# A change to a kernel

A Trainium2 kernel in raw Bass. Each change is traced through the code before it is run; then its result is given, and at the end why.

## The inputs

From the reference program:

~~~python
D_MODEL = 1024
BATCH = 1
SEQ = 256
DEPTH = 1
HEAD_DIM = 64
FOX_HEADS = 8
DIFF_HEADS = 4
FOX_WIDTH = FOX_HEADS * HEAD_DIM
DIFF_WIDTH = DIFF_HEADS * 2 * HEAD_DIM
MIX_WIDTH = FOX_WIDTH + DIFF_WIDTH
IN_WIDTH = 3 * FOX_WIDTH + FOX_HEADS + 3 * DIFF_WIDTH
D_FF = ((8 * D_MODEL // 3 + 255) // 256) * 256
BLOCK_Q = 128
EPS = 1e-6
PLE_DIM = 256
SGU_CHUNK = 128
SGU_GROUPS = 8
SGU_WIDTH = D_MODEL
SGU_GROUP_DIM = SGU_WIDTH // SGU_GROUPS
ATT_HEADS = 16
ATT_WIDTH = ATT_HEADS * HEAD_DIM
MOBA_BLOCK = 256
MOBA_TOPK = 3
Q_CHUNK = 64
REL_BUCKETS = 32
REL_MAX_DIST = 1024
D_FF_2 = 4 * D_MODEL
SPLITS = (SGU_WIDTH, SGU_WIDTH, ATT_WIDTH, ATT_WIDTH, ATT_WIDTH, D_MODEL, D_MODEL)
IN_COLS = sum(SPLITS)
_gather_blocks = jax.vmap(jax.vmap(lambda blocks, idx: blocks[idx]))
_drawn_inputs = setup_inputs
def setup_inputs(seed=0):
    out = dict(first_inputs(seed))
    for name, value in second_inputs(seed + 1).items():
        if name != "x":
            out[name + "_2"] = value
    return out
def setup_inputs(seed=0):
    import zlib
    import numpy as np
    out = dict(_drawn_inputs(seed))
    spreads = {}
    factors = {'ln1_g': 8.0,
     'ln2_g': 8.0,
     'b_f': 8.0,
     'fox_qk_g': 8.0,
     'diff_qk_g': 8.0,
     'diff_lam': 3.128,
     'diff_norm_g': 25.732,
     'ln_v_g_2': 41.912,
     'ln_v_b_2': 64.0,
     'norm_ple_g_2': 200.0,
     'norm_mix_g_2': 8.0,
     'b_sgu_spatial_2': 8.0,
     'rel_bias_2': 27.093,
     'norm_ffn_g_2': 8.0,
     'p_2': 8.0,
     'w_ple_gate_2': 8.0,
     'w_ple_proj_2': 8.0}
    for name, (base, spread) in spreads.items():
        noise = np.random.default_rng([zlib.crc32(name.encode()), seed]).standard_normal(out[name].shape)
        drawn = base * np.exp(spread * noise) if base else spread * noise
        out[name] = __import__('jax').numpy.asarray(drawn.astype(out[name].dtype))
    for name, factor in factors.items():
        out[name] = (out[name] * factor).astype(out[name].dtype)
    return out
~~~

## The kernel

This version passes the check below. Parts that the changes do not touch are left out, as marked.

~~~python
from contextlib import ExitStack
from math import exp as _exp
import numpy as np
import concourse.bass as bass
from concourse import mybir
F32 = mybir.dt.float32
F32R = mybir.dt.float32r
ALU = mybir.AluOpType
ACT = mybir.ActivationFunctionType
AX = mybir.AxisListType.X
P = 128
D = 1024
S = 256
TB = S // P
KC = D // P
HD = 64
FOX, DIFF, MOBA = 8, 4, 16
GATE = HD + FOX
W = 512
DFF = 2816
DFF2 = 4096
EPS = 1e-6
MASKED = -1e30
BUCKETS = 32
LAM_INIT = 0.8 - 0.6 * _exp(0.0)
SKEW = 384
RAW, SPL = 5, 3
STAGE = 19820
C_ID, C_MASK, C_ALIBI, C_HOT = 0, 128, 384, 1408
C_ALL = C_HOT + SKEW
V_LN1, V_B1, V_LN2, V_MIX, V_FFN, V_PLE, V_BS, V_QK, V_DN = 0, 8, 24, 32, 40, 48, 56, 64, 68
V_ALL = 69
V_EARLY = V_LN2
V_C = V_ALL + 3
PAIRS = FOX // 2 + DIFF + MOBA // 2
FOX_P, DIFF_P = FOX // 2, DIFF
BETWEEN = {"fox": (2, 0, 1, 1, 1), 3: (1, 0, 1, 1, 1), "diff": (1, 0, 1, 0, 1), 7: (1, 0, 0, 0, 1),
           "moba": (2, 0, 1, 0, 1), 8: (2, 0, 1, 0, 0), 15: (2, 1, 1, 0, 1)}
def kind_of(u):
    return "fox" if u < FOX_P else "diff" if u < FOX_P + DIFF_P else "moba"
def plan():
    tiles, slabs, order = [], [], []
    def tile(name, n, chunks, operand, width=W):
        tiles.append(dict(name=name, n=n, K=chunks, operand=operand, width=width))
        return len(tiles) - 1
    def slab(T, weight, col, k0, chunks=4, width=W):
        s = len(slabs)
        slabs.append(dict(weight=weight, row=k0 * P, chunks=chunks, col=col, cols=width))
        return [("piece", dict(T=T, k=k0 + j, slab=s, off=j * width, first=j == 0, last=j == chunks - 1))
                for j in range(chunks)]
    def whole(name, n, weight, col, operand, width=W):
        T = tile(name, n, KC, operand, width)
        return slab(T, weight, col, 0, 4, width) + slab(T, weight, col, 4, 4, width) + [("evac", T)]
    def long(name, n, weight, operand, chunks):
        T = tile(name, n, chunks, operand)
        out = []
        for k0 in range(0, chunks, 4):
            out += slab(T, weight, n * W, k0, min(4, chunks - k0))
        return out + [("evac", T)]
    def halves(name, weight, col, operand, ahead, between, after=()):
        Ts = [tile(name, n, KC, operand) for n in range(2)]
        out = slab(Ts[0], weight, col, 0) + ahead + slab(Ts[1], weight, col + W, 0) + between
        for n, T in enumerate(Ts):
            out += slab(T, weight, col + n * W, 4) + [("evac", T)] + (after[n] if after else [])
        return out
    def insert(items, *at):
        out = list(items)
        for pos, steps in sorted(at, reverse=True, key=lambda x: x[0]):
            out[pos:pos] = steps
        return out
    def attention(us, filler, late=()):
        filler = list(filler)
        def fill(n):
            out = []
            while n > 0 and filler:
                it = filler.pop(0)
                out.append(it)
                n -= it[0] in ("piece", "ada")
            while filler and filler[0][0] not in ("piece", "ada"):
                out.append(filler.pop(0))
            return out
        out = []
        for u in us:
            moba, c = kind_of(u) == "moba", BETWEEN.get(u, BETWEEN[kind_of(u)])
            out += [("probs", u)]
            if u != us[-1]:
                out += [("scores", u + 1)]
            if moba and u != us[0]:
                out += [("back", u - 1)]
            out += fill(c[0]) + [("probsT", (u, 0))] + ([("probsT", (u, 1))] if moba else [])
            if u != us[-1]:
                out += [("exp", u + 1)]
            out += fill(c[1])
            if u + 2 <= us[-1]:
                out += [("heads", u + 2)]
            out += fill(c[2])
            if kind_of(u) == "fox":
                out += [("probsT", (u, 1))] + fill(c[3])
            out += [("values", u)] + fill(c[4])
            if u == FOX_P + 2:
                out += [("diffnorm", 0)]
            if u == FOX_P + 3:
                out += [("diffnorm", 1)] + turns("diff", 0, (0,))
        late = filler + list(late)
        if moba:
            out += late[:3] + [("back", us[-1])]
            late = late[3:]
        return out + late
    def turns(kind, n, pairs):
        return [("turn", (kind, n, h)) for h in pairs]
    def parts(kind, n, pairs):
        return [("part", (kind, n, h)) for h in pairs]
    ada = [("ada", j) for j in range(3 * KC)]
    fox = [tile("fox", n, KC, "h") for n in range(3)]
    def rows(j):
        return [("chunk", j), ("rows", j)]
    early = [("split", None)]
    order += [("cond", 0), ("chunk", 0), ("sums0", 0), ("norm", 0), ("rows", 0), ("early", 0), ("xT", 0), ("col", 0), *early,
              ("part0", 0)]
    for j in range(KC):
        slabs.append(dict(weight="w_in", row=j * P, chunks=1, col=0, cols=3 * W))
        step = [("piece", dict(T=fox[n], k=j, slab=j, off=n * W, first=n == 0, last=n == 2)) for n in range(3)]
        if j < KC - 1:
            order += rows(j + 1) + step[:1] + [("xT", j + 1), ("col", j + 1), *early, ("part0", j + 1)]
            order += step[1:]
            order += {KC - 3: [("setup", 0)], KC - 2: [("relbias", 0)]}.get(j, [])
        else:
            order += step[:1] + [("evac", fox[0])] + early + step[1:2] + [("evac", fox[1]), ("vectors", 0)]
            order += step[2:] + [("evac", fox[2])]
    order += early + [("lam", 0), ("fgate", 0), ("unit", 0), ("logf", 0), ("unit", 1)]
    tail = []
    for n in range(3):
        tail += whole("diff", n, "w_in", 3 * W + FOX + n * W, "h")
    tail = insert(tail, (4, early), (6, [("heads", 0)]), (9, early + [("scores", 0), ("heads", 1), ("exp", 0)]),
                  (11, [("unit", 2)]), (20, [("unit", 3)]), *[(20 + j, [ada[8 + j]]) for j in range(6)])
    wo = [tile("w_out", n, KC, "mix") for n in range(2)]
    fill = slab(wo[0], "w_out", 0, 0) + slab(wo[1], "w_out", W, 0)
    tail += insert(fill, *[(2 * j, [ada[14 + j]] + ([("grow", 0)] if j == 2 else [])) for j in range(4)])
    ahead = tail.index(("unit", 2))
    order += tail[:ahead]
    tail = tail[ahead:]
    order += attention(list(range(FOX_P + DIFF_P)), tail, ada[18:20])
    order += ada[20:22] + turns("diff", 0, (1,)) + insert(slab(wo[0], "w_out", 0, 4), (2, [("mod", 1)])) + [("evac", wo[0])]
    order += insert(slab(wo[1], "w_out", W, 4), (1, [("sums", (1, 0))])) + [("evac", wo[1]), ("sums", (1, 1))] + ada[22:24]
    order += [("norm", 1), ("first", 0), ("mod", 2), ("first", 1)]
    order += turns("norm", 1, (0, 1)) + parts("norm", 1, (0, 1)) + [("first", 2), ("first", 3)]
    order += turns("norm", 1, (2, 3)) + [("split", None)] + parts("norm", 1, (2, 3))
    late = []
    for n in range((DFF + W - 1) // W):
        width = min(W, DFF - n * W)
        now = whole("gate", n, "w_gate", n * W, "h", width) + whole("up", n, "w_up", n * W, "h", width)
        order += insert(now, (4, late))
        late = turns("hid", n, range(width // 256))
    order += insert(long("down", 0, "w_down", "hid", DFF // P), (4, late), (8, [("grow", 1)]))
    order += insert(long("down", 1, "w_down", "hid", DFF // P), (6, [("sums", (2, 0)), *turns("norm", 2, (0, 1))]))
    order += [("sums", (2, 1)), ("norm", 2)]
    order += halves("v", "w_in_2", D, "h", turns("norm", 2, (2, 3)), [], [[("spatial", 0)], []])
    order += [("layernorm", 0)]
    for n in (0, 1):
        order += whole("u", n, "w_in_2", n * W, "h")
    for j, name in enumerate(("q", "k", "vatt")):
        for n in (0, 1):
            now = whole(name, n, "w_in_2", 2 * D + j * D + n * W, "h")
            if (j, n) == (2, 1):
                m = FOX_P + DIFF_P
                now = insert(now, (0, [("heads", m)]), (3, [("scores", m), ("heads", m + 1), ("exp", m)]))
            order += now
            if (j, n) == (0, 1):
                order += [("sgu", 0), ("sgu", 1)]
    gates = []
    for n in (0, 1):
        for j, name in enumerate(("ga", "gb")):
            gates += whole(name, n, "w_in_2", 5 * D + j * D + n * W, "h")
    wo = [tile("w_out2", n, KC, "h") for n in range(2)]
    gates = insert(gates, (len(gates) - 7, [("merge", 0)]), (len(gates) - 5, turns("merge", 0, (0, 1))))
    most = slab(wo[0], "w_out_2", 0, 0) + slab(wo[1], "w_out_2", W, 0)
    order += attention(list(range(FOX_P + DIFF_P, PAIRS)), gates, most[:3])
    order += [("merge", 1)] + most[3:6] + turns("merge", 1, (0, 1)) + most[6:]
    order += slab(wo[0], "w_out_2", 0, 4) + [("evac", wo[0])]
    order += insert(slab(wo[1], "w_out_2", W, 4), (2, [("sums", (3, 0)), *turns("norm", 3, (0, 1))]))
    order += [("evac", wo[1]), ("sums", (3, 1)), ("norm", 3)]
    order += halves("ff1", "w_ff1_2", 0, "h", turns("norm", 3, (2, 3)), [])
    turns2 = [turns("hid2", n, (0, 1)) for n in range(DFF2 // W)]
    for n in range(2, DFF2 // W):
        now = whole("ff1", n, "w_ff1_2", n * W, "h")
        order += insert(now, (4, turns2[n - 1] if n > 2 else turns2[0] + turns2[1]))
    order += insert(long("ff2", 0, "w_ff2_2", "hid", DFF2 // P), (4, turns2[-1]), (10, [("pT", 0)]))
    order += insert(long("ff2", 1, "w_ff2_2", "hid", DFF2 // P), (6, [("sums", (4, 0)), *turns("norm", 4, (0, 1))]))
    for n in (0, 1):
        order += long("ple_proj", n, "w_ple_proj_2", "p", 2) + [[("sums", (4, 1)), ("norm", 4)], []][n]
# ... lines 191 to 212 left out
TILES, SLABS, ORDER, TURNS = plan()
assert [p["slab"] for kind, p in ORDER if kind == "piece" and p["first"]] == list(range(len(SLABS)))
LAST_SLAB = {p["T"]: p["slab"] for kind, p in ORDER if kind == "piece"}
STREAM = [it for it in ORDER if it[0] in ("split", "ada", "chunk")]
STREAM_AT = {it: n for n, it in enumerate(STREAM)}
def transfers(it):
    return 2 if it[0] == "chunk" else 1
def spread(ap, n):
    return bass.AP(tensor=ap.tensor, offset=ap.offset, ap=[list(d) for d in ap.ap] + [[0, n]])
def backwards(ap):
    d = [list(x) for x in ap.ap]
    step, n = d[-1]
    return bass.AP(tensor=ap.tensor, offset=ap.offset + step * (n - 1), ap=d[:-1] + [[-step, n]])
def twice(ap):
    d = [list(d) for d in ap.ap]
    return bass.AP(tensor=ap.tensor, offset=ap.offset, ap=[d[0], [0, TB], d[1]])
def slabs_before(step, operand):
    n = 0
    for it in ORDER:
        if it == step:
            return n
        if it[0] == "piece" and it[1]["last"] and TILES[it[1]["T"]]["operand"] == operand:
            n = it[1]["slab"] + 1
    raise ValueError(step)
def turned_head(u, i):
    k = kind_of(u)
    if k == "fox":
        return 2 * u + i
    if k == "diff":
        return FOX + u - FOX_P
    return FOX + DIFF + 2 * (u - FOX_P - DIFF_P) + i
def pair_of_turned(j):
    if j < FOX:
        return j // 2
    if j < FOX + DIFF:
        return FOX_P + j - FOX
    return FOX_P + DIFF_P + (j - FOX - DIFF) // 2
def build(nc, A, out):
    ctx = ExitStack()
    with ctx:
        def sem(name):
            return ctx.enter_context(nc.semaphore(name))
        def sb(name, shape, dt=F32, where=None):
            return (where or ctx).enter_context(nc.sbuf_tensor(name, shape, dt))
        PS = ctx.enter_context(nc.psum_tensor("PS", [P, 8, W], F32))
        skew = nc.dram_tensor("skew_dram", [MOBA, SKEW], F32, kind="Internal")
        g_dram = nc.dram_tensor("g_dram", [2, D], F32, kind="Internal")
# ... lines 260 to 268 left out
        gg.close()
        alibi = sb("alibi", [P, DIFF, 2 * P], F32, g)
        AB = sb("AB", [P, 4, KC], F32, g)
        wfg = tok1[:, 5].rearrange("p t w -> p (t w)")[:, 0:KC * GATE].rearrange("p (k h) -> p k h", k=KC)
# ... lines 273 to 279 left out
        hrs = sb("hrs", [P, 4, TB * 8], F32, g)
        dss = sb("dss", [P, TB * DIFF], F32, g)
        drs = sb("drs", [P, TB * DIFF], F32, g)
        od = tok1[:, 1]
        g1row = tok1[:, 0].rearrange("p t w -> p (t w)")
# ... lines 285 to 295 left out
        _ = sb("setup_space", [P, 1472], F32, gg)
# ... lines 297 to 299 left out
        _ = sb("relrow_space", [P, 1024], F32, gg)
# ... lines 301 to 340 left out
        _ = sb("stage_space", [P, STAGE])
# ... lines 342 to 352 left out
        lam = sb("lam", [P, 6])
# ... lines 354 to 387 left out
        part_lo = sem("part_lo")
        sums0_made = sem("sums0_made")
        gate_w_in = sem("gate_w_in")
        alibi_in = sem("alibi_in")
# ... lines 392 to 494 left out
        def slab_view(t, slot, s):
            m = SLABS[s]
            return t[:, slot, 0:m["chunks"] * m["cols"]]
        def home(s):
            return s % SPL
        def split_view(t, s):
            return t[:, home(s), 0:SLABS[s]["chunks"] * SLABS[s]["cols"]]
        def slabs_under(s):
            return max(0, s - SPL + 1)
        def landed(eng, it):
            n = STREAM_AT[it]
            eng.wait_ge(raw_in[n % RAW], 16 * sum(transfers(STREAM[m]) for m in range(n % RAW, n + 1, RAW)))
            return n % RAW
        def bank0(T):
            return 2 * T if T < 3 else 2 * ((T - 3) % 2)
        def tile_under(T):
            return T - 3 if T < 5 else T - 2
        def tile_ps(T):
            return PS[:, bank0(T):bank0(T) + TB, 0:TILES[T]["width"]]
        def complete(eng, T):
            if T < 2:
                eng.wait_ge(first_done, T + 1)
            else:
                eng.wait_ge(gemm_done, LAST_SLAB[T] + 1)
        def by_rows(T):
            return TILES[T]["name"] in ("w_out", "ple") and TILES[T]["n"] == 1
        def rows_complete(eng, T, t):
            if by_rows(T) and t == 0:
                eng.wait_ge(rows_done, 1 if TILES[T]["name"] == "w_out" else 2)
            else:
                complete(eng, T)
# ... lines 526 to 539 left out
        def turn_bank(q):
            return 4 + (q % 4 if q >= 2 else q % 2)
        def chunk_bank(j):
            return 6 + j % 2
        def row_of(j):
            return mod[:, 0, j % 2 * 256:(j % 2 + 1) * 256]
# ... lines 546 to 559 left out
        def is_affine(key):
            return key[0] == "norm" and key[1] == 1
        def affine(key):
            h = 2 * (key[2] % 2)
            return affb[:, h:h + 2, :]
        def gain_of(key, c):
            kind, n, h = key
            if kind == "norm" and n >= 2:
                v = (V_MIX, V_FFN, V_PLE)[n - 2] + 2 * h + c
                return col[:, v:v + 1]
            if kind == "diff":
                return col[:, V_ALL + 2:V_ALL + 3]
            return 0.5 if kind == "merge" else None
        def heads_of(u):
            k = kind_of(u)
            if k == "moba":
                c = (u - FOX_P - DIFF_P) * P
                return tok2[:, 0, :, c:c + P], tok2[:, 1, :, c:c + P], 0.125, 1.0, (tok2_in, 4)
            j = 0 if k == "fox" else 3
            c = (u if k == "fox" else u - FOX_P) * P
            gq, gk = (V_ALL, V_QK + 1) if k == "fox" else (V_ALL + 1, V_QK + 3)
            return (tok1[:, j, :, c:c + P], tok1[:, j + 1, :, c:c + P],
                    col[:, gq:gq + 1], col[:, gk:gk + 1], (qk_ready, 2 if k == "fox" else 4))
        def scores_sb(u):
            return (sc2 if kind_of(u) == "moba" else sc1)[:, u % 2]
        def probs_T(u):
            return pt2 if kind_of(u) == "moba" else pt1
        def heads_bank(u):
            return 7 if kind_of(u) == "moba" else 4
        def probs_bank(u, n):
            return (4, 6)[n] if kind_of(u) == "moba" else 6
        def squares_of(n, t, h):
            if n in (3, 4):
                return mod[:, t, :]
            return (None, xnb, xnb, None, None, fin)[n][:, t, h * W:(h + 1) * W]
        NSETUP = 6
        NROWS = 10
        QB = ((0, P), (P, 3 * P))
# ... lines 598 to 649 left out
        def _(pe):
            reader = {}
            def take(*banks):
                for b in banks:
                    for s, v in reader.pop(b, ()):
                        pe.wait_ge(s, v)
            def products(out_ap, pairs):
                for n, (a, b) in enumerate(pairs):
                    last = pe.matmul(out_ap, a, b, start=(n == 0), stop=(n == len(pairs) - 1))
                return last
            def operand_ready(T, k):
                name = TILES[T]["operand"]
                if name == "mix":
                    if k < 4:
                        pe.wait_ge(mix_lo, k + 1)
                    else:
                        pe.wait_ge(turn_lo, TURNS[("diff", 0, (k - 4) // 2)] + 1)
                elif TILES[T]["name"] in ("fox", "diff"):
                    pe.wait_ge(part_lo, k + 1)
                elif name == "p":
                    pe.wait_ge(p_lo, 1)
# ... lines 671 to 679 left out
            def operand(T, k, t):
                name = TILES[T]["operand"]
                big = hidT1 if TILES[T]["K"] == DFF // P else hidT2
                src = {"h": hT, "mix": mixT, "p": pT, "hid": big}[name]
                return src[:, 0, k, t * P:(t + 1) * P], src[:, 1, k, t * P:(t + 1) * P]
            for it in ORDER:
# ... lines 686 to 698 left out
                    def product(k, off, t):
                        wh = split_view(whi, s)[:, off:off + width]
                        wl = split_view(wlo, s)[:, off:off + width]
                        ah, al = operand(T, k, t)
                        o = PS[:, bank0(T) + t, 0:width]
                        end = k == TILES[T]["K"] - 1
                        pe.matmul(o, ah, wh, start=(k == 0), stop=False)
                        pe.matmul(o, ah, wl, start=False, stop=False)
                        return pe.matmul(o, al, wh, start=False, stop=end)
# ... lines 708 to 817 left out
                elif kind == "fgate":
                    pe.wait_ge(wfg_lo, 1)
                    pe.wait_ge(part_lo, KC)
                    pe.wait_ge(wfg_hi, 1)
                    take(6)
# ... lines 823 to 863 left out
                elif kind == "probsT":
# ... lines 865 to 869 left out
                    elif kind_of(u) == "diff":
                        pe.wait_ge(diff_p, u - FOX_P + 1)
                    else:
                        pe.wait_ge(exp_done, 2 * a + 2)
# ... lines 874 to 879 left out
                elif kind == "values":
# ... lines 881 to 893 left out
                    else:
                        j = turned_head(u, 0)
                        pe.wait_ge(probs_sb, j + 2)
                        pe.wait_ge(*((tok_in, 3) if kd == "fox" else (tok2_in, 6)))
                        c = (u if kd == "fox" else u - FOX_P - DIFF_P) * P
                        v = (tok1 if kd == "fox" else tok2)[:, 2, :, c:c + P]
                        for t in range(TB):
                            for n in range(2):
                                last = pe.matmul(PS[n * HD:(n + 1) * HD, 5, t * P:S], v[:, t, n * HD:(n + 1) * HD],
                                                 pt[:, (j + n) % 2, t * S:S + t * P], start=t == 0, stop=t == 1)
                        reader[5] = [(value_in, u + 1)] if kd == "fox" else [(ybT_in, u - FOX_P - DIFF_P + 1)]
                    last.then_inc(value_ps, 1)
                elif kind == "back":
                    m = i - FOX_P - DIFF_P
                    take(4)
                    pe.wait_ge(ybT_in, m + 1)
# ... lines 910 to 941 left out
        def _(act):
            own = 0
            act.dma_start(crow[:, :], A["c"].rearrange("a (r q) -> (a r) q", q=P)).then_inc(cond_in, 16)
            act.dma_start(con[:, C_ID:C_ID + P], A["constants"][:, C_ID:C_ID + P]).then_inc(cond_in, 16)
            act.dma_start(vec[V_LN1:V_LN1 + KC, :], A["ln1_g"].rearrange("a (r q) -> (a r) q", q=P)).then_inc(early_in, 16)
            act.dma_start(vec[V_B1:V_B1 + 2 * KC, :], A["b_ada"][:, 0:2 * D].rearrange("a (r q) -> (a r) q", q=P)
                          ).then_inc(early_in, 16)
            def squares(n, h):
                if n == 1:
                    act.wait_ge(rel_out, 16)
                if n in (3, 4):
                    act.wait_ge(sums_made, 4 * (n - 1) + 2 * h)
                for t in range(TB):
                    act.wait_ge(x_done, 2 * (2 * n - 2 + h) + t + 1)
                    act.activation(squares_of(n, t, h), x[:, t, h * W:(h + 1) * W], ACT.Square,
                                   accum_out=nss[:, n, t, h:h + 1]).then_inc(sums_made, 1)
            for it in ORDER:
# ... lines 959 to 975 left out
                elif kind == "cond":
                    act.wait_ge(c_col, 1)
                    act.activation(cond[:, 0, :], col[:, V_C:V_C + KC], ACT.Tanh, scale=0.5).then_inc(cond_th, 1)
                elif kind == "setup":
                    act.wait_ge(zeroed, 1)
                    act.wait_ge(gate_w_in, 32)
                    act.activation(wfgs[:, 0], wfg[:, :, :], ACT.Copy).then_inc(wfg_hi, 1)
                elif kind == "lam":
                    act.wait_ge(lam_dot, 1)
                    act.activation(lam[:, 2:4], lam[:, 0:2], ACT.Exp).then_inc(lam_exp, 1)
                elif kind == "sums" and i != (5, 0):
                    squares(*i)
# ... lines 988 to 990 left out
                elif kind == "part" or kind == "turn" and not is_affine(i):
# ... lines 992 to 1000 left out
                    else:
# ... lines 1002 to 1006 left out
                        else:
# ... lines 1008 to 1010 left out
                            last.then_inc(turn_hi, 1)
                elif kind == "fgate":
                    act.wait_ge(fg_abs, 2)
                    act.activation(fgt[:, 1, :], fgt[:, 1, :], ACT.Exp).then_inc(act_step, 1)
                    own += 1
                    act.wait_ge(act_step, own)
                    act.activation(fgt[:, 1, :], fgt[:, 1, :], ACT.Ln, bias=1.0).then_inc(fg_log, 1)
                elif kind == "logf":
                    act.wait_ge(cum_made, 1)
                    act.wait_ge(zeroed, 2)
                    act.activation(ncum[0:GATE, 0, :], fgt[:, 3, :], ACT.Copy, scale=-1.0).then_inc(ncum_hi, 1)
                elif kind == "heads":
                    u, slot = i, i % 2
                    _, _, gq, gk, _ = heads_of(u)
                    act.wait_ge(heads_ps, u + 1)
                    if u >= 2:
                        act.wait_ge(score_ps, 2 * (u - 1))
                    act.activation(qT[:, slot, 0, :], PS[:, heads_bank(u), 0:S], ACT.Copy, scale=gq)
                    act.activation(kT[:, slot, 0, :], PS[:, heads_bank(u), S:2 * S], ACT.Copy, scale=gk).then_inc(heads_hi, 1)
                elif kind == "exp":
                    sc = scores_sb(i)
                    for n in range(2):
                        a = 2 * i + n
                        for t, (c0, c1) in enumerate(QB):
                            act.wait_ge(smax, 2 * a + t + 1)
                            act.activation(sc[:, n, c0:c1], sc[:, n, c0:c1], ACT.Exp, bias=nmax[:, a, t:t + 1],
                                           scale=-1.0, accum_out=lsum[:, a, t:t + 1]).then_inc(exp_done, 1)
                elif kind == "probsT":
                    u, n = i
                    j = turned_head(u, n)
                    act.wait_ge(probs_ps, j + 1)
                    if j >= 2:
                        act.wait_ge(value_ps, pair_of_turned(j - 2) + 1)
                    act.activation(probs_T(u)[:, j % 2, :], PS[:, probs_bank(u, n), 0:3 * P], ACT.Copy).then_inc(probs_sb, 1)
                elif kind == "values":
                    u, kd = i, kind_of(i)
                    act.wait_ge(value_ps, u + 1)
                    if kd == "fox":
                        if u:
                            act.wait_ge(mix_lo, u)
                        act.activation(valT[:, :], PS[:, 5, 0:S], ACT.Copy).then_inc(value_in, 1)
                        act.wait_ge(value_in, u + 1)
                        act.activation(mixT[:, 0, u, :], valT[:, :], ACT.Copy).then_inc(mix_hi, 1)
                    elif kd == "moba":
                        m = u - FOX_P - DIFF_P
                        if m >= 1:
                            act.wait_ge(back_ps, m)
                        act.activation(ybT, PS[:, 5, 0:S], ACT.Copy).then_inc(ybT_in, 1)
                    else:
                        h = u - FOX_P
                        act.activation(od[:, :, h * P:(h + 1) * P], PS[:, 5, 0:S].rearrange("p (t d) -> p t d", t=TB),
                                       ACT.Copy).then_inc(od_in, 1)
# ... lines 1063 to 1075 left out
                elif kind == "evac":
                    T = i
# ... lines 1078 to 1080 left out
                    def rows(out, func, factor, n):
                        act.wait_ge(norm_rs, n)
                        for t in range(TB):
                            last = act.activation(out[:, t, :], PS[:, bank0(T) + t, :], func, scale=factor[:, n, t:t + 1])
                        return last
                    if name in ("fox", "diff", "v", "u", "q", "k", "vatt", "ga", "gb", "gate", "ff1", "ple_proj"):
                        complete(act, T)
                    if name in ("fox", "diff"):
                        j = n + (0 if name == "fox" else 3)
                        act.activation(tok1[:, j], ps, ACT.Copy).then_inc(tok_in, 1)
# ... lines 1091 to 1099 left out
                    elif name in ("q", "k", "vatt"):
                        j = ("q", "k", "vatt").index(name)
                        rows(tok2[:, j, :, cols], ACT.Copy, rs, 2).then_inc(tok2_in, 1)
                    elif name == "ga":
# ... lines 1104 to 1131 left out
        def _(dve):
            own = [0]
            def then(ins):
                ins.then_inc(dve_step, 1)
                own[0] += 1
                dve.wait_ge(dve_step, own[0])
            def whole(t):
                return t.bitcast(F32)
            dve.memset(table[BUCKETS:BUCKETS + 1, :], MASKED).then_inc(table_set, 1)
            for it in ORDER:
# ... lines 1142 to 1149 left out
                elif kind == "cond":
# ... lines 1151 to 1157 left out
                    dve.tensor_scalar(cond32[:, :, :], spread(cond[:, 1, :], 32), 0.5, None, ALU.mult
                                      ).then_inc(cond_made, 1)
                elif kind == "early":
                    dve.wait_ge(early_ps, 1)
                    dve.tensor_copy(col[:, 0:V_EARLY], PS[:, 5, 0:V_EARLY]).then_inc(early_col, 1)
# ... lines 1163 to 1181 left out
                elif kind == "part0":
                    dve.wait_ge(part_hi, i + 1)
                    dve.wait_ge(aff_made, i + 1)
                    dve.tensor_tensor(hT[:, 1, i, :], aff1[:, i % 2, :], whole(hT[:, 0, i, :]), ALU.subtract
                                      ).then_inc(part_lo, 1)
                elif kind == "vectors":
                    dve.wait_ge(vec_ps, 1)
# ... lines 1189 to 1219 left out
                    def columns(b, j0):
                        return PS[:, b, :].rearrange("p (c j r) -> p j c r", c=4, j=4)[:, j0:j0 + 2, :, 0]
# ... lines 1222 to 1256 left out
                elif kind in ("part", "turn"):
# ... lines 1258 to 1268 left out
                    else:
# ... lines 1270 to 1276 left out
                        else:
# ... lines 1278 to 1281 left out
                            last.then_inc(turn_lo, 1)
                elif kind == "fgate":
                    dve.wait_ge(fg_ps, 1)
                    dve.tensor_scalar(fgt[:, 0, :], PS[0:GATE, 6, 0:S], bf[:, :], None, ALU.add).then_inc(fg_abs, 1)
                    dve.wait_ge(fg_abs, 1)
                    dve.scalar_tensor_tensor(out=fgt[:, 1, :], in0=fgt[:, 0, :], scalar=-1.0, in1=fgt[:, 0, :],
                                             op0=ALU.mult, op1=ALU.min).then_inc(fg_abs, 1)
                elif kind == "logf":
                    dve.wait_ge(fg_log, 1)
                    then(dve.scalar_tensor_tensor(out=fgt[:, 2, :], in0=fgt[:, 0, :], scalar=0.0, in1=fgt[:, 1, :],
# ... lines 1292 to 1296 left out
                    dve.scalar_tensor_tensor(out=ncum[0:GATE, 1, :], in0=fgt[:, 3, :], scalar=-1.0,
                                             in1=whole(ncum[0:GATE, 0, :]), op0=ALU.mult, op1=ALU.subtract
                                             ).then_inc(ncum_lo, 1)
                elif kind == "unit":
                    j = (0, 1, 3, 4)[i]
                    dve.wait_ge(hrs_made, i + 1)
                    dve.wait_ge(tok_in, j + 1)
                    t = tok1[:, j].rearrange("p t (h d) -> p (t h) d", d=HD)
                    dve.tensor_tensor(t, t, spread(hrs[:, i, :], HD), ALU.mult).then_inc(qk_ready, 1)
                elif kind == "heads":
                    u, slot = i, i % 2
                    _, _, gq, gk, _ = heads_of(u)
# ... lines 1309 to 1312 left out
                    dve.scalar_tensor_tensor(out=kT[:, slot, 1, :], in0=PS[:, heads_bank(u), S:2 * S], scalar=gk,
                                             in1=whole(kT[:, slot, 0, :]), op0=ALU.mult, op1=ALU.subtract
                                             ).then_inc(heads_lo, 1)
                elif kind == "scores":
                    u, kd, sc = i, kind_of(i), scores_sb(i)
                    if u == 0:
                        dve.wait_ge(rel_out, 16)
                    for n in range(2):
                        a = 2 * u + n
                        dve.wait_ge(score_ps, a + 1)
                        if u >= 2 and (kd != "moba" or kind_of(u - 2) == "moba"):
                            dve.wait_ge(probs_ps, turned_head(u - 2, n if kind_of(u - 2) != "diff" else 0) + 1)
                        if kd == "fox":
                            if a == 0:
                                dve.wait_ge(setup_in, 16 * NSETUP)
                            bias = [mask[:, P:2 * P], mask]
                        elif kd == "diff":
                            dve.wait_ge(alibi_in, 16)
                            bias = [alibi[:, u - FOX_P, P:2 * P], alibi[:, u - FOX_P, :]]
                        else:
                            if u == FOX_P + DIFF_P:
                                dve.wait_ge(rel_in, 16)
                            h = a - 2 * (FOX_P + DIFF_P)
                            bias = [toep[:, h, 0:P], toep[:, h, :]]
                        for t, (c0, c1) in enumerate(QB):
                            made, score = sc[:, n, c0:c1], PS[:, 5 + n, c0:c1]
                            if kd == "moba":
                                made, score = backwards(made), backwards(score)
                            dve.tensor_tensor_reduce(made, score, bias[t], -1.0, 3e38,
                                                     ALU.add, ALU.min, nmax[:, a, t:t + 1]).then_inc(smax, 1)
                elif kind == "probs":
                    u, kd, sc = i, kind_of(i), scores_sb(i)
                    for n in range(2):
                        a = 2 * u + n
                        dve.wait_ge(exp_done, 2 * a + 2)
                        then(dve.reciprocal(rinv[:, a, :], lsum[:, a, :]))
                        if kd == "fox":
                            for t, (c0, c1) in enumerate(QB):
                                last = dve.tensor_scalar(sc[:, n, c0:c1], sc[:, n, c0:c1], rinv[:, a, t:t + 1], None,
                                                         ALU.mult)
                            last.then_inc(fox_p, 1)
                    if kd == "diff":
                        a = 2 * u
                        if u == FOX_P:
                            dve.wait_ge(lam_made, 1)
                        then(dve.tensor_scalar(rinv[:, a + 1, :], rinv[:, a + 1, :], lam[:, 4:5], None, ALU.mult))
                        for t, (c0, c1) in enumerate(QB):
                            last = dve.tensor_scalar(sc[:, 1, c0:c1], sc[:, 1, c0:c1], rinv[:, a + 1, t:t + 1], None,
                                                     ALU.mult)
                        then(last)
                        for t, (c0, c1) in enumerate(QB):
                            last = dve.scalar_tensor_tensor(out=sc[:, 0, c0:c1], in0=sc[:, 0, c0:c1],
                                                            scalar=rinv[:, a, t:t + 1], in1=sc[:, 1, c0:c1],
                                                            op0=ALU.mult, op1=ALU.subtract)
                        last.then_inc(diff_p, 1)
                elif kind == "values":
                    u, kd = i, kind_of(i)
                    if kd == "fox":
                        dve.wait_ge(mix_hi, u + 1)
                        dve.tensor_tensor(mixT[:, 1, u, :], valT[:, :], whole(mixT[:, 0, u, :]), ALU.subtract
# ... lines 1373 to 1379 left out
                elif kind == "back":
                    m = i - FOX_P - DIFF_P
                    dve.wait_ge(back_ps, m + 1)
                    inv = rinv[:, 2 * i:2 * i + 2, :].rearrange("p n t -> p t n")
# ... lines 1384 to 1425 left out
                elif kind == "evac":
                    T = i
                    name, n, width = TILES[T]["name"], TILES[T]["n"], TILES[T]["width"]
                    ps, cols = tile_ps(T), slice(n * W, (n + 1) * W)
                    if name in ("fox", "diff") and n < 2:
                        m = n + (0 if name == "fox" else 2)
                        dve.wait_ge(sq_in, m + 1)
                        dve.tensor_reduce(hss[:, m, :], sq[:, :, :].rearrange("p t (h d) -> p (t h) d", d=HD), AX,
                                          ALU.add).then_inc(hss_in, 1)
                    elif name in ("w_out", "down"):
                        row, tmp, m = (g1row, sq, n) if name == "w_out" else (g2row[:, :], tmpb, 2 + n)
                        dve.wait_ge(g1_row if name == "w_out" else g2_row, 16)
                        if name == "w_out":
                            dve.wait_ge(dsq_in, DIFF)
                        if n:
                            dve.wait_ge(x_done, 2 * m)
# ... lines 1442 to 1487 left out
        def _(pool):
            own = [0]
            def then(ins):
                ins.then_inc(pool_step, 1)
                own[0] += 1
                pool.wait_ge(pool_step, own[0])
            def inverse_root(dst, sums, width):
                then(pool.tensor_scalar(dst, sums, 1.0 / width, EPS, ALU.mult, ALU.add))
                n = dst.shape[-1]
                return pool.tensor_tensor(dst, dst, expo[:, 0:n], ALU.pow)
            bias = A["b_ada"]
            then(pool.memset(expo[:, :], -0.5))
            then(pool.memset(bf[:, :], 0.0))
            pool.memset(wfg[:, :, FOX:HD], 0.0).then_inc(zeroed, 1)
            pool.wait_ge(zeroed, 1)
            pool.memset(ncum[:, :, :].bitcast(F32), 0.0).then_inc(zeroed, 1)
            for it in ORDER:
                kind, i = it
                if kind == "relbias":
                    pool.wait_ge(rel_row, 1)
                    pool.dma_start(skew.ap(), relrow[:, :]).then_inc(rel_out, 16)
                    for j in range(4):
                        pool.dma_start(mod[32 * j:32 * j + 32, 1:3, :],
                                       bass.AP(tensor=bias.tensor, offset=bias.offset + (4 + j) * W,
                                               ap=[[0, 32], [4 * W, 2], [1, W]])).then_inc(late_bias_in, 16)
                    pool.dma_start(alibi[:, :, :], A["constants"][:, C_ALIBI:C_HOT].rearrange("p (h k) -> p h k", h=DIFF)
                                   ).then_inc(alibi_in, 16)
                elif kind == "final":
                    for t in range(TB):
                        c = slice(t, t + 1)
                        pool.wait_ge(sums_made, 4 * 4 + 2 + t + 1)
                        then(pool.tensor_tensor(nss[:, 5, c, 0], nss[:, 5, c, 0], nss[:, 5, c, 1], ALU.add))
                        inverse_root(nrs[:, 5, c], nss[:, 5, c, 0], D).then_inc(norm_rs, 1)
                elif kind == "norm":
                    n = i
                    if n == 1:
                        for t in range(TB):
                            pool.wait_ge(sums_made, 3 + t)
                            then(pool.tensor_tensor(nss[:, 1, t:t + 1, 0], nss[:, 1, t:t + 1, 0], nss[:, 1, t:t + 1, 1], ALU.add))
                            last = inverse_root(nrs[:, 1, t:t + 1], nss[:, 1, t:t + 1, 0], D)
                            last.then_inc(rs1_made, 1)
                        continue
                    if n:
                        pool.wait_ge(sums_made, 4 * n)
                        then(pool.tensor_tensor(nss[:, n, :, 0], nss[:, n, :, 0], nss[:, n, :, 1], ALU.add))
# ... lines 1533 to 1542 left out
                    if n == 0:
                        pool.wait_ge(norm_rs, 1)
                        pool.dma_start(lamb[:, :, :], A["diff_lam"].to_broadcast([P, 4, HD])).then_inc(setup_in, 16)
                        pool.dma_start(hot[:, :], A["constants"][0:BUCKETS + 1, C_HOT:C_ALL]).then_inc(setup_in, 16)
                        pool.dma_start(table[0:BUCKETS, :], A["rel_bias_2"]).then_inc(setup_in, 16)
                        for r in (0, HD):
                            pool.dma_start(bf[r:r + FOX, :], A["b_f"].rearrange("a h -> h a")).then_inc(setup_in, 16)
                        pool.dma_start(con[:, C_MASK:C_ALIBI], A["constants"][:, C_MASK:C_ALIBI]).then_inc(setup_in, 16)
                    elif n == 2:
                        pool.wait_ge(gemm_done, slabs_before(("norm", 2), "hid"))
                        pool.wait_ge(x_done, 8)
                        pool.dma_start(ws[:, :, :], A["w_sgu_spatial_2"][0].rearrange("g t s -> t g s")
                                       ).then_inc(ws_in, 16)
                        for n, name in enumerate(("ln_v_g_2", "ln_v_b_2")):
                            pool.dma_start(lngb[:, n, :], A[name].to_broadcast([P, D])).then_inc(ln_in, 16)
                    elif n == 3:
                        pool.wait_ge(score_ps, 2 * PAIRS)
                        pool.dma_start(pin[:, :, :], A["p_2"][0, 0].rearrange("(t p) f -> p t f", p=P)).then_inc(p_in, 16)
                    elif n == 4:
                        pool.wait_ge(gemm_done, slabs_before(("norm", 4), "hid"))
                        pool.dma_start(gfin[:, :], A["norm_final_g_2"].rearrange("(a d) -> a d", a=1).to_broadcast([P, D])
                                       ).then_inc(gfin_in, 16)
                elif kind == "unit":
                    pool.wait_ge(hss_in, i + 1)
                    inverse_root(hrs[:, i, :], hss[:, i, :], HD).then_inc(hrs_made, 1)
                elif kind == "grow":
                    pool.wait_ge(mod_in, 1 + i)
                    pool.dma_start(g_dram.ap()[i].rearrange("(j w) -> j w", j=2), mod[64 * i:64 * i + 64:32, 1 + i, :]
                                   ).then_inc(g_out, 16)
                    pool.wait_ge(g_out, 16 * (i + 1))
                    if i == 0:
                        pool.wait_ge(heads_ps, FOX_P)
                    else:
                        pool.wait_ge(gemm_done, slabs_before(it, "hid"))
                    pool.dma_start((g1row, g2row[:, :])[i], g_dram.ap()[i:i + 1, :].to_broadcast([P, D])
                                   ).then_inc((g1_row, g2_row)[i], 16)
                elif kind == "diffnorm":
                    c = slice(2 * TB * i, 2 * TB * (i + 1))
                    pool.wait_ge(dsq_in, 2 * i + 2)
                    inverse_root(drs[:, c], dss[:, c], 2 * HD).then_inc(drs_made, 1)
                elif kind == "spatial":
                    pool.wait_ge(ws_in, 16)
                    pool.affine_select(out=ws[:, :, :], in_=ws[:, :, :], compare_op=ALU.is_ge, fill=0.0, base=0,
                                       pattern=[[0, 8], [-1, P]], channel_multiplier=1).then_inc(ws_low, 1)
                elif kind == "layernorm":
# ... lines 1588 to 1599 left out
def q_affine(key):
    return key[2]
def constants():
    c = np.zeros((P, C_ALL), np.float32)
    c[:, C_ID:C_ID + P] = np.eye(P)
    dist = P + np.arange(P)[:, None] - np.arange(2 * P)[None, :]
    c[:, C_MASK:C_MASK + 2 * P] = np.where(dist >= 0, 0.0, MASKED)
    for h in range(DIFF):
        slope = 2.0 ** (-8.0 * (h + 1) / DIFF)
        c[:, C_ALIBI + h * 2 * P:C_ALIBI + (h + 1) * 2 * P] = np.where(dist >= 0, -slope * dist, MASKED)
    far = np.arange(SKEW) - (P - 1)
    exact = BUCKETS // 2
# ... lines 1612 to 1614 left out
    bucket = np.where(far < 0, BUCKETS, np.where(far < exact, np.maximum(far, 0), np.minimum(large, BUCKETS - 1)))
    c[bucket, C_HOT + np.arange(SKEW)] = 1.0
    return c
_INS = ["x", "c", "ln1_g", "ln2_g", "w_ada", "b_ada", "w_in", "b_f", "fox_qk_g", "diff_qk_g", "diff_lam",
# ... lines 1619 to 1621 left out
def kernel(**inputs):
# ... lines 1623 to 1626 left out
    for name in _INS + ["constants"]:
        a = constants() if name == "constants" else np.ascontiguousarray(inputs[name])
        arrays[f"in_{name}"] = a
        args[name] = nc.dram_tensor(f"in_{name}", a.shape, mybir.dt.from_np(a.dtype), kind="ExternalInput").ap()
    result = nc.dram_tensor("out_x", (1, S, D), F32, kind="ExternalOutput").ap()
# ... lines 1632 to 1635 left out
~~~

## The check

Each version is built for the chip and then run in the instruction-level simulator with its race detector on. The run must end, and the outputs must be finite and agree with the reference within bounds. A version can fail by a data race, a semaphore race, a deadlock, NaN or inf, wrong values, a read of memory that it has not written, or a refusal by the build. The simulator fills memory that was never written with NaN and refuses most reads of bytes that still belong to an earlier tile.

## Change 1, to the kernel above

~~~diff
--- before.py
+++ after.py
@@ -34,7 +34,7 @@
 V_C = V_ALL + 3
 PAIRS = FOX // 2 + DIFF + MOBA // 2
 FOX_P, DIFF_P = FOX // 2, DIFF
-BETWEEN = {"fox": (2, 0, 1, 1, 1), 3: (1, 0, 1, 1, 1), "diff": (1, 0, 1, 0, 1), 7: (1, 0, 0, 0, 1),
+BETWEEN = {"fox": (2, 1, 0, 1, 1), 2: (2, 0, 1, 1, 1), 3: (2, 0, 1, 1, 0), "diff": (2, 0, 1, 0, 1), 6: (2, 0, 1, 0, 0), 7: (1, 0, 1, 0, 0),
            "moba": (2, 0, 1, 0, 1), 8: (2, 0, 1, 0, 0), 15: (2, 1, 1, 0, 1)}
 def kind_of(u):
     return "fox" if u < FOX_P else "diff" if u < FOX_P + DIFF_P else "moba"
@@ -82,15 +82,11 @@
         out = []
         for u in us:
             moba, c = kind_of(u) == "moba", BETWEEN.get(u, BETWEEN[kind_of(u)])
-            out += [("probs", u)]
             if u != us[-1]:
                 out += [("scores", u + 1)]
             if moba and u != us[0]:
                 out += [("back", u - 1)]
-            out += fill(c[0]) + [("probsT", (u, 0))] + ([("probsT", (u, 1))] if moba else [])
-            if u != us[-1]:
-                out += [("exp", u + 1)]
-            out += fill(c[1])
+            out += fill(c[0]) + [("probsT", (u, 0))] + ([("probsT", (u, 1))] if moba else []) + fill(c[1])
             if u + 2 <= us[-1]:
                 out += [("heads", u + 2)]
             out += fill(c[2])
@@ -123,23 +119,23 @@
         if j < KC - 1:
             order += rows(j + 1) + step[:1] + [("xT", j + 1), ("col", j + 1), *early, ("part0", j + 1)]
             order += step[1:]
-            order += {KC - 3: [("setup", 0)], KC - 2: [("relbias", 0)]}.get(j, [])
+            order += {KC - 5: [("setup", 0)], KC - 4: [("relbias", 0)], KC - 3: [("vectors", 0)]}.get(j, [])
         else:
-            order += step[:1] + [("evac", fox[0])] + early + step[1:2] + [("evac", fox[1]), ("vectors", 0)]
+            order += step[:1] + [("evac", fox[0])] + early + step[1:2] + [("evac", fox[1])]
             order += step[2:] + [("evac", fox[2])]
-    order += early + [("lam", 0), ("fgate", 0), ("unit", 0), ("logf", 0), ("unit", 1)]
+    order += [("fgate", 0), ("unit", 0), ("unit", 1), ("logf", 0)] + early
     tail = []
     for n in range(3):
         tail += whole("diff", n, "w_in", 3 * W + FOX + n * W, "h")
-    tail = insert(tail, (4, early), (6, [("heads", 0)]), (9, early + [("scores", 0), ("heads", 1), ("exp", 0)]),
-                  (11, [("unit", 2)]), (20, [("unit", 3)]), *[(20 + j, [ada[8 + j]]) for j in range(6)])
+    tail = insert(tail, (4, early), (6, [("heads", 0)]), (7, early), (9, [("scores", 0), ("heads", 1), ("lam", 0)]),
+                  (14, [("unit", 2)]), (21, [("unit", 3)]), *[(13 + 2 * j, [ada[8 + j]]) for j in range(7)])
     wo = [tile("w_out", n, KC, "mix") for n in range(2)]
     fill = slab(wo[0], "w_out", 0, 0) + slab(wo[1], "w_out", W, 0)
-    tail += insert(fill, *[(2 * j, [ada[14 + j]] + ([("grow", 0)] if j == 2 else [])) for j in range(4)])
-    ahead = tail.index(("unit", 2))
+    tail += insert(fill, *[(2 * j, [ada[15 + j]] + ([("grow", 0)] if j == 2 else [])) for j in range(4)])
+    ahead = tail.index(("lam", 0)) + 4
     order += tail[:ahead]
     tail = tail[ahead:]
-    order += attention(list(range(FOX_P + DIFF_P)), tail, ada[18:20])
+    order += attention(list(range(FOX_P + DIFF_P)), tail, ada[19:20])
     order += ada[20:22] + turns("diff", 0, (1,)) + insert(slab(wo[0], "w_out", 0, 4), (2, [("mod", 1)])) + [("evac", wo[0])]
     order += insert(slab(wo[1], "w_out", W, 4), (1, [("sums", (1, 0))])) + [("evac", wo[1]), ("sums", (1, 1))] + ada[22:24]
     order += [("norm", 1), ("first", 0), ("mod", 2), ("first", 1)]
@@ -163,7 +159,7 @@
             now = whole(name, n, "w_in_2", 2 * D + j * D + n * W, "h")
             if (j, n) == (2, 1):
                 m = FOX_P + DIFF_P
-                now = insert(now, (0, [("heads", m)]), (3, [("scores", m), ("heads", m + 1), ("exp", m)]))
+                now = insert(now, (0, [("heads", m)]), (3, [("scores", m), ("heads", m + 1)]))
             order += now
             if (j, n) == (0, 1):
                 order += [("sgu", 0), ("sgu", 1)]
@@ -1027,7 +1023,7 @@
                         act.wait_ge(score_ps, 2 * (u - 1))
                     act.activation(qT[:, slot, 0, :], PS[:, heads_bank(u), 0:S], ACT.Copy, scale=gq)
                     act.activation(kT[:, slot, 0, :], PS[:, heads_bank(u), S:2 * S], ACT.Copy, scale=gk).then_inc(heads_hi, 1)
-                elif kind == "exp":
+                elif kind == "scores":
                     sc = scores_sb(i)
                     for n in range(2):
                         a = 2 * i + n
@@ -1340,8 +1336,6 @@
                                 made, score = backwards(made), backwards(score)
                             dve.tensor_tensor_reduce(made, score, bias[t], -1.0, 3e38,
                                                      ALU.add, ALU.min, nmax[:, a, t:t + 1]).then_inc(smax, 1)
-                elif kind == "probs":
-                    u, kd, sc = i, kind_of(i), scores_sb(i)
                     for n in range(2):
                         a = 2 * u + n
                         dve.wait_ge(exp_done, 2 * a + 2)
@@ -1510,8 +1504,6 @@
                         pool.dma_start(mod[32 * j:32 * j + 32, 1:3, :],
                                        bass.AP(tensor=bias.tensor, offset=bias.offset + (4 + j) * W,
                                                ap=[[0, 32], [4 * W, 2], [1, W]])).then_inc(late_bias_in, 16)
-                    pool.dma_start(alibi[:, :, :], A["constants"][:, C_ALIBI:C_HOT].rearrange("p (h k) -> p h k", h=DIFF)
-                                   ).then_inc(alibi_in, 16)
                 elif kind == "final":
                     for t in range(TB):
                         c = slice(t, t + 1)
@@ -1565,6 +1557,10 @@
                 elif kind == "unit":
                     pool.wait_ge(hss_in, i + 1)
                     inverse_root(hrs[:, i, :], hss[:, i, :], HD).then_inc(hrs_made, 1)
+                    if i == 1:
+                        pool.wait_ge(part_lo, KC)
+                        pool.dma_start(alibi[:, :, :], A["constants"][:, C_ALIBI:C_HOT].rearrange("p (h k) -> p h k", h=DIFF)
+                                       ).then_inc(alibi_in, 16)
                 elif kind == "grow":
                     pool.wait_ge(mod_in, 1 + i)
                     pool.dma_start(g_dram.ap()[i].rearrange("(j w) -> j w", j=2), mod[64 * i:64 * i + 64:32, 1 + i, :]
~~~

### Trace

1. The hunks, in order.
- `BETWEEN`: new filler counts for u = 0, 1 and 3..7. These set how many pieces are placed around each attention step.
- `attention`: the `("probs", u)` and `("exp", u + 1)` items go, and `fill(c[1])` directly follows probsT.
- Prologue: `setup`, `relbias` and `vectors` move to j = 3, 4 and 5; `lam` leaves; `logf` follows `unit 1`; one `early` follows them.
- Tail: new insert positions for the second split, `lam`, unit 2, unit 3, ada 8..14 and ada 15..18. `ahead` becomes `tail.index(("lam", 0)) + 4`.
- Second attention: `("exp", m)` is dropped.
- ACT: the exp body is keyed on `scores` (smax, exp_done, nmax, lsum, sc).
- DVE: the probs body joins `scores` (rinv, fox_p, diff_p, lam_made).
- Pool: the alibi DMA moves from `relbias` to `unit 1`, behind `part_lo >= KC`.

2. Merged scores/exp/probs. PE makes score_ps, and DVE does four reduces with `.then_inc(smax, 1)`. ACT waits `smax, 2 * a + t + 1` and increments exp_done, and DVE then waits `exp_done, 2 * a + 2`.
- For u = 0, smax reaches 4, and exp_done reaches 2 and then 4.
- For u = 9, a = 18 and 19; smax reaches 40, and DVE waits for 38 and then 40.
- For u = 15, a = 30 and 31; exp_done reaches 64.
- Could this cycle inside one event? DVE issues all four reduces before its first exp_done wait, so ACT is never starved. The names `u, kd, sc` are bound at the top of the scores branch.

3. Does the earlier probs work overwrite a live sc slot? scores(u+1) writes slot (u+1)%2, whose last reader is probsT(u-1). The line `dve.wait_ge(probs_ps, turned_head(u - 2, ...) + 1)` covers it, and PE issues probsT(u-1) before scores(u+1). rinv and lsum are indexed by a and never reused. The slot is safe.

4. lam. For u = FOX_P = 4, DVE waits `lam_made, 1` inside scores(4). `("lam", 0)` now follows heads 1, well before scores(4), so the count exists. Whether lamb shares bytes with a buffer written meanwhile rests on left-out allocations and stays undecided.

5. The alibi DMA. Pool at unit 1 waits for `part_lo` 8; the eighth increment comes from part0(7), inserted at j = 6, ahead of unit 1. DVE reads alibi only after `alibi_in, 16` at scores(4). No cycle arises. The bank used by `vectors` while fox tiles hold banks 0..5 is in left-out lines.

6. Ada count. The tail insert gives 8..14 and the w_out insert gives 15..18. `ada[19:20]`, `ada[20:22]` and `ada[22:24]` follow. Each of 8..23 appears once. The number of early splits after the fox tiles is unchanged; the one at position 7 is slab 11, which needs slab 8 finished, and slab 8 holds diff pieces 0..3. That is satisfied.

7. The filler order must be expanded. Each `whole("diff", ...)` is 8 pieces and an evac, so items 0..7 are pieces and 8 is evac; 9..16 are pieces and 17 is evac; 18..25 are pieces and 26 is evac. ada8 goes to 13, ada9 to 15, ada10 to 17, ada11 to 19, ada12 to 21, ada13 to 23 and ada14 to 25. unit 2 goes to 14 and unit 3 to 21. At position 21, `sorted(..., reverse=True)` keeps equal keys in given order: unit 3 is inserted first and ada12 is then put in front of it. The order there is 20, ada12, unit 3, 21.
`ahead` passes lam and items 9, 10 and 11 out before attention, so filler begins: 12, ada8, 13, unit2, 14, ada9, 15, 16, ada10, evac17, 18, ada11, 19, 20, ada12, unit3, 21.

8. Run `attention`; `n -= it[0] in ("piece", "ada")`, so an ada counts.
- u = 0, (2,1,0,1,1): scores 1; 12, ada8; probsT(0,0); 13, trailing unit2; heads 2; probsT(0,1); 14; values 0; ada9.
- u = 1, (2,1,0,1,1): scores 2; 15, 16; probsT(1,0); ada10, trailing evac17; heads 3; probsT(1,1); 18; values 1; ada11.
- u = 2, (2,0,1,1,1): scores 3; 19, 20; probsT(2,0); `fill(0)`, whose head is ada12, so nothing is popped; **heads 4**; then fill(1): ada12, trailing unit3.
Thus heads(4) stands before unit(3).

9. Does heads(4) need unit(3)? Pair 4 is the first diff pair. `heads_of` gives `tok1[:, 3]`, `tok1[:, 4]` and `(qk_ready, 2 if k == "fox" else 4)`. qk_ready is incremented once per `unit` event on DVE, with `j = (0, 1, 3, 4)[i]`; unit 3 scales `tok1[:, 4]`, the diff keys. Value 4 therefore comes only from unit 3. ACT and DVE discard the fifth field, leaving PE as its user; PE's heads body is left out, but the needed value is printed.

10. Can DVE reach unit 3 first? DVE walks ORDER in sequence, and the Trainium skill states that VectorE's queue is strict FIFO. Its heads(4) computes `kT[:, slot, 1, :]` from PS and `whole(kT[:, slot, 0, :])`, which ACT writes after `act.wait_ge(heads_ps, u + 1)`, i.e. 5. Its own wait lines are in the left-out 1309-1312, yet that operand is ACT's output, so DVE must be held for it. The cycle is: PE heads(4) waits for qk_ready 4; DVE unit(3) stands behind DVE heads(4); DVE heads(4) waits for ACT heads(4); ACT waits for heads_ps 5 from PE heads(4).

11. Does the same walk clear the old schedule, as a test of the method? There the filler begins at unit2 and item 11, with ada8 and unit3 between 19 and 20. u = 0 with (2,0,1,1,1) takes 11..15. u = 1 takes 16, evac17, 18, then 19, then ada8 with trailing unit3. unit 3 falls inside u = 1, before heads(4) of u = 2. The count agrees with a working kernel, and the new one misses by a single filler slot.

12. Remaining places. Moba: back(u-1) waits for ybT_in from values(u-1), which precedes scores(u+1) on ACT, so that chain runs forward. DVE back(u-1) comes after its exp_done wait, and ACT's exp(u+1) needs only smax.

13. Weighing. The merged softmax chain, alibi and ada counts close on printed lines; the lamb bytes and the vectors bank stay open and are only possible faults. The order of heads(4) before unit(3) holds on every schedule, since it is fixed in ORDER. Left-out lines 191-212 could alter ORDER, but no printed line suggests that they move units. The forecast is a hang in the first attention loop, at u = 2.

Verdict before the run: it deadlocks (chance of passing: 6 in 100).

### Result

The version deadlocked.

~~~text
DeadlockException: Deadlock detected!
simulate(): machine quiescent with 29 timeline(s) still parked — deadlock:
  Core 0: DVE waits for PE, PE waits for DVE.
  Core 0: DVE is stuck at I-6660 (EventSemaphore, just before kernel.py:1307): heads_ps (Sem175) is 4 and must be >= 5. PE I-1068 (Matmult, kernel.py:832) would add 1, but comes 3 instructions after I-1065, where PE is stuck; 11 more instructions would add to it.
  Core 0: PE is stuck at I-1065 (Matmult, kernel.py:832): qk_ready (Sem174) is 3 and must be >= 4. DVE I-6665 (TensorTensor, kernel.py:1301) would add 1, but comes 4 instruct
~~~

## Trying a fix

Steps 8 to 10 found it: PE I-1065 holds heads(4) at qk_ready 3 of 4, DVE I-6660 at heads_ps 4 of 5, and unit 3's I-6665 follows. Insert position 21 must become 20, still after evac17; the message is cut.

~~~diff
--- before.py
+++ after.py
@@ -129,5 +129,5 @@
         tail += whole("diff", n, "w_in", 3 * W + FOX + n * W, "h")
     tail = insert(tail, (4, early), (6, [("heads", 0)]), (7, early), (9, [("scores", 0), ("heads", 1), ("lam", 0)]),
-                  (14, [("unit", 2)]), (21, [("unit", 3)]), *[(13 + 2 * j, [ada[8 + j]]) for j in range(7)])
+                  (14, [("unit", 2)]), (20, [("unit", 3)]), *[(13 + 2 * j, [ada[8 + j]]) for j in range(7)])
     wo = [tile("w_out", n, KC, "mix") for n in range(2)]
     fill = slab(wo[0], "w_out", 0, 0) + slab(wo[1], "w_out", W, 0)
~~~

The first filler of u = 2 becomes 19, unit 3, 20, and a unit costs no count, so heads(4) follows unit 3 and no other piece or ada moves. evac17, which feeds unit 3, stays in u = 1, and evac26 precedes values(4). The run had not reached scores(4), the alibi read or the merged moba steps; a second fault there, or in left-out buffer sharing, is the main risk. Chance of passing: 80 in 100.

The patched version passed the check.

The run confirms that the new order ends in the simulator; the patched version was not run on a chip. The patch cures the fault: one insert position changes, no wait is removed, and `unit 3` still follows evac17. It gives up only the slot of `unit 3` behind piece 20. Giving pair 2 a second `BETWEEN` count of 1 would also place it before heads(4), by the printed filler walk; that was not run. So position 21 did not have to become 20: that move is one choice among those that put `unit 3` first.

## Why change 1 failed

Every engine walks one `ORDER` in sequence, so an item that supplies a semaphore value must stand before the item in which another engine waits for it, if the supplying engine would otherwise be held, in that item or before its own, by a wait that only the waiting engine's later work can satisfy. Here DVE would reach `unit 3` only after heads(4), where it waits for the `heads_ps` count that PE adds in heads(4) after its `qk_ready` wait. The printed `heads_of` count and the `unit` increments give the rule here. Before the change, the position of `unit 3` inside pair 1 protected these lines; no wait did.

A chip would hang too (not run), since the Trainium skill names unsatisfiable semaphore waits as a hang cause.

The trace in hindsight. The forecast was right, for the real cause. Steps 7 to 9 decided it, and their filler walk recounts correctly; step 11's recount of the old order also holds. Step 10 says "DVE heads(4) waits for ACT heads(4)" and puts ACT in the cycle. The message shows DVE parked directly on `heads_ps`, so the reported cycle has two engines, PE and DVE. That step and the PE wait in step 9 rested on left-out lines; the message confirms the PE wait. The doubts over the `lamb` bytes and the bank of `vectors` were not settled by the failure; the patched version keeps both placements and passes in the simulator.

To carry over. When filler counts or insert positions change in a list that all engines walk in order, expand the list by hand. Where an item producing a semaphore value comes after the item that waits for it, check whether the producing engine can reach it without a wait that depends on the waiting engine's later work, above all at a change of kind such as the first diff pair.
